# A change to a kernel

A Trainium2 kernel in raw Bass. Each change is traced through the code before it is run; then its result is given, and at the end why.

## The inputs

From the reference program:

~~~python
D_MODEL = 1024
BATCH = 1
SEQ = 256
DEPTH = 2
CHUNK = 64
QBLK = 128
N_ATTN_HEADS = 8
ATTN_HEAD_DIM = 64
N_IDX_HEADS = 8
IDX_HEAD_DIM = 64
TOPK_MAX = 256
N_GLA_HEADS = 4
GLA_HEAD_K = 64
GLA_HEAD_V = 128
GLA_GATE_RANK = 16
GLA_GATE_TAU = 16.0
D_FF = 2816
PLE_DIM = 256
EPS = 1e-6
ATTN_W = N_ATTN_HEADS * ATTN_HEAD_DIM
IDX_Q_W = N_IDX_HEADS * IDX_HEAD_DIM
GLA_K_W = N_GLA_HEADS * GLA_HEAD_K
GLA_V_W = N_GLA_HEADS * GLA_HEAD_V
SPLIT_SIZES = (ATTN_W, ATTN_W, ATTN_W, IDX_Q_W, IDX_HEAD_DIM, N_IDX_HEADS,
               GLA_K_W, GLA_K_W, GLA_V_W, GLA_V_W, GLA_GATE_RANK, D_MODEL, D_MODEL)
W_IN = 5720
kernel_name = "hybrid_dsa_gla_macaron_ple"
_drawn_inputs = setup_inputs
def setup_inputs(seed: int = 0) -> dict:
    key = jax.random.key(seed)
    ks = jax.random.split(key, 24)
    nrm = lambda k, shape, fan: jax.random.normal(k, shape, jnp.float32) * (fan ** -0.5)
    gain = lambda k, shape: 1.0 + 0.01 * jax.random.normal(k, shape, jnp.float32)
    L = DEPTH
    return {
        "x": jax.random.normal(ks[0], (BATCH, SEQ, D_MODEL), jnp.float32),
        "p": jax.random.normal(ks[1], (DEPTH, BATCH, SEQ, PLE_DIM), jnp.float32),
        "w_in": nrm(ks[2], (L, D_MODEL, W_IN), D_MODEL),
        "gla_gate_w2": nrm(ks[3], (L, GLA_GATE_RANK, GLA_K_W), GLA_GATE_RANK),
        "gla_gate_b": 0.1 * jax.random.normal(ks[4], (L, GLA_K_W), jnp.float32),
        "gla_norm": gain(ks[5], (L, GLA_HEAD_V)),
        "w_branch_a": nrm(ks[6], (L, ATTN_W, D_MODEL), ATTN_W),
        "w_branch_b": nrm(ks[7], (L, GLA_V_W, D_MODEL), GLA_V_W),
        "w_out": nrm(ks[8], (L, D_MODEL, D_MODEL), D_MODEL),
        "norm_ff1": gain(ks[9], (L, D_MODEL)),
        "norm_mix": gain(ks[10], (L, D_MODEL)),
        "norm_ff2": gain(ks[11], (L, D_MODEL)),
        "norm_ple": gain(ks[12], (L, D_MODEL)),
        "ff1_w_gate": nrm(ks[13], (L, D_MODEL, D_FF), D_MODEL),
        "ff1_w_up": nrm(ks[14], (L, D_MODEL, D_FF), D_MODEL),
        "ff1_w_down": nrm(ks[15], (L, D_FF, D_MODEL), D_FF),
        "ff2_w_gate": nrm(ks[16], (L, D_MODEL, D_FF), D_MODEL),
        "ff2_w_up": nrm(ks[17], (L, D_MODEL, D_FF), D_MODEL),
        "ff2_w_down": nrm(ks[18], (L, D_FF, D_MODEL), D_FF),
        "ple_w_proj": nrm(ks[19], (L, PLE_DIM, D_MODEL), PLE_DIM),
        "ple_w_gate": nrm(ks[20], (L, D_MODEL, D_MODEL), D_MODEL),
        "norm_final": gain(ks[21], (D_MODEL,)),
    }
def setup_inputs(seed=0):
    import zlib
    import numpy as np
    out = dict(_drawn_inputs(seed))
    spreads = {}
    factors = {'gla_gate_b': 3.043,
     'gla_norm': 8.0,
     'norm_ff1': 4.909,
     'norm_mix': 3.511,
     'norm_ff2': 8.0,
     'norm_ple': 8.0,
     'norm_final': 5.49}
    for name, (base, spread) in spreads.items():
        noise = np.random.default_rng([zlib.crc32(name.encode()), seed]).standard_normal(out[name].shape)
        drawn = base * np.exp(spread * noise) if base else spread * noise
        out[name] = __import__('jax').numpy.asarray(drawn.astype(out[name].dtype))
    for name, factor in factors.items():
        out[name] = (out[name] * factor).astype(out[name].dtype)
    return out
~~~

## The kernel

This version passes the check below. Parts that the changes do not touch are left out, as marked.

~~~python
from contextlib import ExitStack
import numpy as np
import concourse.bass as bass
from concourse import mybir
F32 = mybir.dt.float32
F32R = mybir.dt.float32r
ACT = mybir.ActivationFunctionType
ALU = mybir.AluOpType
AX_X = mybir.AxisListType.X
P = 128
EPS = 1e-6
N_FF = 11
FF1 = 0
MIX = 3 * N_FF
AV, SMALL, IQ, GQ, GK, AQ, AK, GV, GR = MIX, MIX + 2, MIX + 3, MIX + 5, MIX + 6, MIX + 7, MIX + 9, MIX + 11, MIX + 13
MGA, MGB, BRA, BRB, WOUT = MIX + 15, MIX + 19, MIX + 23, MIX + 25, MIX + 27
FF2 = WOUT + 4
PROJ = FF2 + 3 * N_FF
PGATE = PROJ + 1
CHUNKS = PGATE + 4
DOWN = 2 * N_FF
WOUT_BANKS = (6, 1, 4, 6)
DOWN_BANKS = (4, 6, 4, 6)
LAST_TILES = (5, 7)
UP_BANKS = (6, 7, 0, 1, 2, 3)
SLOTS = 3
T = 256
D = 1024
LO_PLACE = 128
MOVING_PLACE = 192
BEFORE_HB = 96
TURNS = CHUNKS // SLOTS
assert CHUNKS % SLOTS == 0
COL = dict(aq=0, ak=512, av=1024, iq=1536, ik=2048, iw=2112, gq=2120, gk=2376, gv=2632, gr=3144, ga=3656,
           mga=3672, mgb=4696)
GA_ROW = 8
JOBS = ["av0", "av1", "small", "iq0", "iq1", "wi"] + [f"sc{j}" for j in range(8)] + [
    "gq", "gk", "glog", "aq0", "aq1", "ak0", "ak1", "gv0", "gv1", "kdT", "lg0", "lg1", "gr0", "gr1", "U0", "U1"]
for _j in range(7):
    JOBS += [f"mg{_j}", f"pT{_j}", f"lv{_j}0", f"lv{_j}1"]
    JOBS += [f"lg{_j + 2}", f"lg{_j + 3}"] if _j in (0, 2, 4) else []
    JOBS += [f"oa{_j // 2 - 1}"] if _j in (2, 4, 6) else []
JOBS += ["mg7", "pT7", "go0", "go1", "oa3", "go2", "go3", "ya0", "ya1", "gT0", "gT1", "ya2", "ya3",
         "yb0", "yb1", "yb2", "yb3"]
MIX_BANKS = 8
BANK_OF = {j: i % MIX_BANKS for i, j in enumerate(JOBS[:JOBS.index("mg0")])}
# ... lines 47 to 49 left out
INDEX_OF = {j: sum(1 for i in JOBS[:n] if BANK_OF[i] == BANK_OF[j]) for n, j in enumerate(JOBS)}
PER_BANK = [sum(1 for j in JOBS if BANK_OF[j] == b) for b in range(MIX_BANKS)]
LAST_IN_BANK = [[j for j in JOBS if BANK_OF[j] == b][-1] for b in range(MIX_BANKS)]
BY_CHUNK = ("small", "iq", "gq", "gk", "aq", "ak", "av", "gv", "gr", "mg")
FILLED_JOBS = [j for j in JOBS if not j.startswith(BY_CHUNK) and j not in ("ya1", "ya3", "yb1", "yb3")]
FILLS = [sum(1 for j in FILLED_JOBS if BANK_OF[j] == b) for b in range(MIX_BANKS)]
FILL_OF = {j: sum(1 for i in FILLED_JOBS[:n + 1] if BANK_OF[i] == BANK_OF[j]) for n, j in enumerate(FILLED_JOBS)}
STEPS = [(qt, r, m) for qt in range(2) for m in range(2) for r in range(2)]
REPLACED = -3.3e38
INADMISSIBLE = -2.9e38
FAR = -1e30
VECTOR_STEPS, SCALAR_STEPS, POOL_STEPS = 65, 8, 14
def hybrid_trunk(nc, a, out):
    L_N = a["gla_gate_w2"].shape[0]
    with ExitStack() as ctx:
        def sb(name, shape, dt=F32):
            line = 16
            held = ctx.enter_context(nc.sbuf_tensor(name, [*shape[:-1], -(-shape[-1] // line) * line], dt))
            return held[(slice(None),) * (len(shape) - 1) + (slice(0, shape[-1]),)]
        def sem(name):
            return ctx.enter_context(nc.semaphore(name))
        psum = ctx.enter_context(nc.psum_tensor("psum", [P, 8, 512], F32))
        bank = [psum[:, b, :] for b in range(8)]
# ... lines 73 to 75 left out
        w_hi = sb("w_hi", [P, SLOTS, 2048], F32R)
        sb("before_w_lo", [P, LO_PLACE // 4])
        w_lo = sb("w_lo", [P, SLOTS, 2048], F32R)
        sb("before_hA", [P, (MOVING_PLACE - LO_PLACE) % 512 // 4])
        hA = [sb(f"hA_{part}", [P, 8, T], F32R) for part in ("hi", "lo")]
        small_hi = sb("small_hi", [P, 4, 512], F32R)
        small_lo = sb("small_lo", [P, 4, 512], F32R)
        gates = sb("gates", [P, 16, T])
        consts = sb("consts", [P, P + 6 * 64 + 512])
        silu = sb("silu", [P, 512])
        hidden = sb("hidden", [P, 2, 512])
        rb = sb("rb", [P, T])
        total = sb("total", [P, T])
        diag = sb("diag", [P, 2, P])
        ones = sb("ones", [P, P])
        w2 = sb("w2", [24, 256])
        gnorm = sb("gnorm", [P, P])
        gate_a, gate_b = gates[:, 0:8, :], gates[:, 8:16, :]
        gate_sum, gate_act, up_sum, gated_up = (gates[:, 2 * i:2 * i + 2, :] for i in range(4))
        oa_hi, oa_lo = (b[:, 2:4, :].rearrange("p c n -> p (c n)").rearrange("p (k t) -> p k t", t=T)
                        for b in (small_hi, small_lo))
        obT_hi, obT_lo = (b[:, 0:2, :].rearrange("p c n -> p (c n)").rearrange("p (k t) -> p k t", t=T)
                          for b in (small_hi, small_lo))
        pT_hi_, pT_lo_ = (b[:, 2, :].rearrange("p (k t) -> p k t", t=T) for b in (small_hi, small_lo))
        zg = silu
# ... lines 101 to 112 left out
        wi = sb("wi", [P, 2, 8])
# ... lines 114 to 122 left out
        with ExitStack() as over:
            over.enter_context(nc.sbuf_tensor("before_hB", [P, BEFORE_HB], F32))
            hB = [over.enter_context(nc.sbuf_tensor(f"hB_{part}", [P, 8, T], F32R)) for part in ("hi", "lo")]
            hid = [over.enter_context(nc.sbuf_tensor(f"hid_{part}", [P, 22, T], F32R)) for part in ("hi", "lo")]
# ... lines 127 to 132 left out
        iqT = sb("iqT", [P, 4, T])
        ikT = sb("ikT", [P, 2, T])
# ... lines 135 to 155 left out
        def both(t):
            return t.unsqueeze(1).to_broadcast([P, 2, t.shape[-1]])
        def high(pair):
            return psum[:, pair:pair + 2, 0:T]
# ... lines 160 to 162 left out
        chunk_done = [sem(f"chunk_done{s}") for s in range(SLOTS)]
        half_landed = sem("half_landed")
        piece_hi = sem("piece_hi")
        piece_lo = sem("piece_lo")
        next_hi = sem("next_hi")
        next_lo = sem("next_lo")
        const_landed = sem("const_landed")
        masks_landed = sem("masks_landed")
        gain_landed = sem("gain_landed")
        x_landed = [sem(f"x_landed{i}") for i in range(2)]
        layer_landed = sem("layer_landed")
        p_landed = sem("p_landed")
        w2_zeroed = sem("w2_zeroed")
        half_ready = sem("half_ready")
        ones_ready = sem("ones_ready")
        x_done = sem("x_done")
        h_hi_ready = sem("h_hi_ready")
        h_ready = sem("h_ready")
        sq_done = sem("sq_done")
        sq_added = sem("sq_added")
        sums_done = sem("sums_done")
# ... lines 184 to 208 left out
        drained = [sem(f"drained{b}") for b in range(MIX_BANKS)]
# ... lines 210 to 234 left out
        pe_ticks, dve_ticks, pool_ticks, sp_ticks = (sem(f"{e}_ticks") for e in ("pe", "dve", "pool", "sp"))
        START = 1
        def start_counts(eng, sems):
            for s in sems:
                eng.sem_inc(s, START)
        def wait_stands_alone(eng, ticks):
            eng.sem_inc(ticks, 1)
        def turn(L, n, g=0):
            return n % SLOTS, L * TURNS + n // SLOTS + g + 1
        def wait_drained(eng, L, job):
            eng.wait_ge(drained[BANK_OF[job]], L * PER_BANK[BANK_OF[job]] + INDEX_OF[job] + 1 + START)
        def wait_filled(eng, L, job):
            eng.wait_ge(filled[BANK_OF[job]], L * FILLS[BANK_OF[job]] + FILL_OF[job])
        def wait_free(eng, L, job):
            eng.wait_ge(drained[BANK_OF[job]], L * PER_BANK[BANK_OF[job]] + INDEX_OF[job] + START)
        def of_norm(L, k, pair):
            return (L * 4 + k) * 4 + pair
        def piece(i):
            return slice(512 * i, 512 * i + 512)
        block = ctx.enter_context(nc.Block())
        @block.sync
        def _(sp):
            def chunk(L, n):
                s, t = turn(L, n)
                if L or n >= SLOTS:
                    sp.wait_ge(lo_ready[s], t - 1 + START)
                    wait_stands_alone(sp, sp_ticks)
                at = L * CHUNKS + n
                sp.dma_start(raw[:, s, :], a["weights"][at]).then_inc(landed[s], 16)
            def layer(L, last):
                sp.wait_ge(h_ready, of_norm(L, 0, 4))
                sp.wait_ge(w2_zeroed, 1)
                wait_stands_alone(sp, sp_ticks)
                sp.dma_start(gains[:, 1:5, :], a["gains"][L, :, 1:5, :]).then_inc(layer_landed, 16)
                sp.dma_start(w2[GA_ROW:GA_ROW + 16, :], a["gla_gate_w2"][L]).then_inc(layer_landed, 16)
                sp.dma_start(gbias[:, :], a["gla_gate_b"][L].rearrange("(c p) -> p c", p=P),
                             allow_slow_non_contiguous=True).then_inc(layer_landed, 16)
                sp.dma_start(gnorm[:, :], a["gla_norm"][L].rearrange("(o n) -> o n", o=1).to_broadcast([P, P])
                             ).then_inc(layer_landed, 16)
                for n in range(SLOTS, CHUNKS if last else CHUNKS + SLOTS):
                    chunk(L, n)
                    if n == FF2 + 8:
                        sp.wait_ge(hidden_lo, L * 22 + 12)
                        wait_stands_alone(sp, sp_ticks)
                        sp.dma_start(p_in, a["p"][L]).then_inc(p_landed, 16)
            for i in range(2):
                sp.dma_start(x[:, 4 * i:4 * i + 4, :], a["x"][:, 4 * i:4 * i + 4, :]).then_inc(x_landed[i], 16)
                if i == 0:
                    sp.dma_start(gains[:, 0, :], a["gains"][0, :, 0, :]).then_inc(gain_landed, 16)
                half = slice(1024 * i, 1024 * i + 1024)
                sp.dma_start(raw[:, 0, half], a["weights"][0, :, half]).then_inc(landed[0] if i else half_landed, 16)
            chunk(0, 1)
            chunk(0, 2)
            sp.dma_start(ident, a["consts"][:, 0:P]).then_inc(const_landed, 16)
            sp.dma_start(consts[:, P:], a["consts"][:, P:]).then_inc(masks_landed, 16)
            for L in range(L_N - 1):
                layer(L, False)
            layer(L_N - 1, True)
            for i in range(4):
                sp.wait_ge(out_ready, i + 1)
                sp.dma_start(out[:, 2 * i:2 * i + 2, :], final[:, 2 * i:2 * i + 2, :]).then_inc(stored, 16)
            sp.wait_ge(stored, 64)
        @block.tensor
        def _(pe):
            def operands(L, n, g=0):
                s, t = turn(L, n, g)
                pe.wait_ge(lo_ready[s], t + START)
                return s
            def three(o, lh, ll, rh, rl, start, stop):
                pe.matmul(o, lh, rh, start=start, stop=False)
                pe.matmul(o, ll, rh, start=False, stop=False)
                return pe.matmul(o, lh, rl, start=False, stop=stop)
            def by_columns(s, o, h, columns=(0, 1)):
                wh, wl = (w[:, s, :].rearrange("p (k n) -> p k n", n=256) for w in (w_hi, w_lo))
                for c in columns:
                    for k in range(8):
                        mm = three(o[:, c * T:(c + 1) * T], wh[:, k, c * P:(c + 1) * P], wl[:, k, c * P:(c + 1) * P],
                                   h[0][:, k, :], h[1][:, k, :], k == 0, k == 7)
                return mm
            def pairs(s, first, h, c, ks):
                wh, wl = (w[:, s, :].rearrange("p (k n) -> p k n", n=256) for w in (w_hi, w_lo))
                for k in ks:
                    mm = three(bank[first + c][:, 0:T], wh[:, k, c * P:(c + 1) * P], wl[:, k, c * P:(c + 1) * P],
                               h[0][:, k, :], h[1][:, k, :], k == 0, k == 7)
                return mm
            def by_pairs(s, first, h):
                pairs(s, first, h, 0, range(8))
                pairs(s, first, h, 1, range(8)).then_inc(chunk_done[s], 1)
            def by_tokens(s, o, h, ks, first, last, ahead=None):
                wh, wl = (w[:, s, :].rearrange("p (k n) -> p k n", n=512) for w in (w_hi, w_lo))
                for i, k in enumerate(ks):
                    if ahead is not None:
                        ahead(k)
                    for t in range(2):
                        mm = three(o(t), h[0][:, k, t * P:(t + 1) * P], h[1][:, k, t * P:(t + 1) * P],
                                   wh[:, i, :], wl[:, i, :], first and i == 0, last and i == len(ks) - 1)
                return mm.then_inc(chunk_done[s], 1)
            def token_sums(L, k, b):
                pe.wait_ge(sq_added, of_norm(L, k, 4) + START)
                for t in range(2):
                    mm = pe.matmul(bank[b][:, T + t:T + t + 1], total[:, t * P:(t + 1) * P], ones[:, 0:1], start=True, stop=True)
                mm.then_inc(sums_done, 1)
            def spread(L, k, b):
                pe.wait_ge(diag_done, L * 4 + k + 1)
                pe.matmul(bank[b][:, 0:T], ones[:, :], diag[:, :, :].rearrange("p a t -> p (a t)"), start=True, stop=True
                          ).then_inc(rb_sum, 1)
            def ffn(L, off, f, h):
                F = L * 22 + f * 11
# ... lines 343 to 381 left out
                for c in range(N_FF):
                    s = operands(L, off + DOWN + c)
                    wh, wl = (w[:, s, :].rearrange("p (u n) -> p u n", n=256) for w in (w_hi, w_lo))
                    for u in range(8):
# ... lines 386 to 396 left out
                        if k == 21 and m < 3:
                            mm.then_inc(acc_ready, 1)
                    mm.then_inc(chunk_done[s], 1)
            def mix(L):
                def done(mm, name):
                    mm.then_inc(filled[BANK_OF[name]], 1)
                def chunk(n, name):
                    s = operands(L, n)
                    wait_free(pe, L, name)
                    by_columns(s, bank[BANK_OF[name]], hA).then_inc(chunk_done[s], 1)
                    return s
                def scores(qT_, kT_, name, j):
                    qt, _, m = STEPS[j]
                    nk = P * (qt + 1)
                    for r in range(2):
                        wait_free(pe, L, f"{name}{j + r}")
                    for i in range(2):
                        for r in range(2):
                            rows = slice(64 * r, 64 * r + 64)
                            mm = pe.matmul(bank[BANK_OF[f"{name}{j + r}"]][:, i * nk:(i + 1) * nk], qT_[rows, 2 * m + i, qt * P:(qt + 1) * P],
                                           kT_(rows, 2 * m + i, nk), start=True, stop=True)
                            if i:
                                done(mm, f"{name}{j + r}")
                for t in range(2):
                    wait_free(pe, L, f"av{t}")
                def tiles_ready(k):
                    if k % 2 == 0:
                        pe.wait_ge(h_ready, of_norm(L, 1, k // 2 + 1))
                av = lambda t: bank[BANK_OF[f"av{t}"]]
                by_tokens(operands(L, AV), av, hA, range(0, 4), True, False, tiles_ready)
                token_sums(L, 1, 6)
                by_tokens(operands(L, AV + 1), av, hA, range(4, 8), False, True, tiles_ready)
                spread(L, 1, 6)
                chunk(SMALL, "small")
                chunk(IQ, "iq0")
                chunk(IQ + 1, "iq1")
                wait_drained(pe, L, "small")
                wait_free(pe, L, "wi")
                pe.wait_ge(const_landed, 16)
                for t in range(2):
                    mm = pe.transpose(bank[BANK_OF["wi"]][:, t * P:(t + 1) * P], ikT[:, 1, t * P:(t + 1) * P], ident)
                done(mm, "wi")
                for j in range(0, 8, 2):
                    if j < 4:
                        wait_drained(pe, L, f"iq{j // 2}")
                    scores(iqT, lambda rows, hp, nk: ikT[rows, 0, 0:nk], "sc", j)
                chunk(GQ, "gq")
                chunk(GK, "gk")
                pe.wait_ge(layer_landed, (L + 1) * 64)
                wait_free(pe, L, "glog")
                for c in range(2):
                    mm = pe.matmul(bank[BANK_OF["glog"]][:, c * T:(c + 1) * T], w2[:, c * P:(c + 1) * P], ikT[0:24, 1, :],
                                   start=True, stop=True)
                done(mm, "glog")
                for i in range(2):
                    chunk(AQ + i, f"aq{i}")
                for i in range(2):
                    chunk(AK + i, f"ak{i}")
                def logits(j):
                    scores(qT, lambda rows, hp, nk: kT[rows, hp, 0:nk], "lg", j)
                for n, c in [(GV, "gv"), (GR, "gr")]:
# ... lines 458 to 473 left out
                for b, chunks in enumerate(((0, 2), (1,))):
# ... lines 475 to 485 left out
                    done(mm, f"U{b}")
                def turn_prob(j):
                    qt, r, m = STEPS[j]
                    name = f"pT{j}"
                    pe.wait_ge(prob_ready, L * 8 + j + 1)
                    wait_free(pe, L, name)
                    nb = qt + 1
                    for i in range(2):
                        for kt in range(nb):
                            q = i * nb + kt
                            mm = pe.transpose(bank[BANK_OF[name]][:, q * P:(q + 1) * P],
                                              prob[:, j % 2, i * nb * P + kt * P:i * nb * P + (kt + 1) * P], ident)
                    done(mm, name)
# ... lines 499 to 513 left out
                def level(l):
                    if l:
                        pe.wait_ge(lev_ready, L * 8 + 2 + l)
                    kk, qq = (gkT, gqT) if l == 0 else (klev, qlev)
                    for hh in range(2):
                        wait_free(pe, L, f"lv{l}{hh}")
                    for q in range(4):
                        for hh in range(2):
                            rows = slice(64 * hh, 64 * hh + 64)
                            cols, qs = P, qq[rows, q * P:(q + 1) * P]
                            if l:
                                cols, qs = 64, qs.rearrange("p (n w) -> p n w", w=1 << l)[:, :, 1 << l - 1:1 << l]
                            mm = pe.matmul(bank[BANK_OF[f"lv{l}{hh}"]][:, q * cols:(q + 1) * cols], kk[rows, q * P:(q + 1) * P],
                                           qs, start=True, stop=True)
                            if q == 3:
                                done(mm, f"lv{l}{hh}")
                for j in range(7):
                    chunk(MGA + j, f"mg{j}")
                    if j == 0:
                        wait_drained(pe, L, "av1")
                    level(j)
                    turn_prob(j)
                    if j in (0, 2, 4):
                        logits(j + 2)
                    if j in (2, 4, 6):
                        attend(j // 2 - 1)
                chunk(MGA + 7, "mg7")
                turn_prob(7)
                def gla_out(t):
                    for hh in range(2):
                        wait_free(pe, L, f"go{2 * t + hh}")
# ... lines 545 to 565 left out
                def turn_gla():
                    for t in range(2):
                        name = f"gT{t}"
                        wait_drained(pe, L, f"go{2 * t}")
                        wait_drained(pe, L, f"go{2 * t + 1}")
                        if BANK_OF[name] != BANK_OF[f"go{2 * t + 1}"]:
                            wait_free(pe, L, name)
                        for h in range(4):
                            mm = pe.transpose(bank[BANK_OF[name]][:, h * P:(h + 1) * P], go[:, t, h * P:(h + 1) * P], ident)
                        done(mm, name)
# ... lines 576 to 670 left out
        def _(act):
            steps = [0]
            def step(L, ins):
                ins.then_inc(scalar_step, 1)
                steps[0] += 1
                act.wait_ge(scalar_step, L * SCALAR_STEPS + steps[0])
            def split(L, n, g=0):
                s, t = turn(L, n, g)
                act.wait_ge(landed[s], t * 16)
                act.wait_ge(chunk_done[s], t - 1 + START)
                act.activation(w_hi[:, s, :], raw[:, s, :], ACT.Copy).then_inc(hi_ready[s], 1)
            def chunk_products(L, n, g=0):
                s, t = turn(L, n, g)
                act.wait_ge(chunk_done[s], t + START)
            def squares(L, k, m):
                act.wait_ge(sq_added, of_norm(L, k, m) + START)
                act.activation(squared[:, :, :], x[:, 2 * m:2 * m + 2, :], ACT.Square).then_inc(sq_done, 1)
            def take_pair(L, k, m, h, squares_too=True):
                if k:
                    act.wait_ge(x_done, L * 16 + 4 * (k - 1) + m + 1)
                if k == 1 and m == 0:
                    act.wait_ge(layer_landed, (L + 1) * 64)
                for c in (2 * m, 2 * m + 1):
                    dst = final[:, c, :] if h is None else h[0][:, c, :]
                    ins = act.activation(dst, x[:, c, :], ACT.Copy, scale=gains[:, k, c:c + 1])
                ins.then_inc(h_hi_ready, 1)
                if squares_too:
                    squares(L, k, m)
            def split_pieces(L, n):
                s, t = turn(L, n)
                act.wait_ge(landed[s], t * 16)
                act.wait_ge(chunk_done[s], t - 1 + START)
                for i in range(4):
                    act.activation(w_hi[:, s, piece(i)], raw[:, s, piece(i)], ACT.Copy).then_inc(piece_hi if i < 3 else hi_ready[s], 1)
            def take_rb(L, k, b):
                act.wait_ge(rb_sum, L * 4 + k + 1)
                act.activation(rb[:, :], bank[b][:, 0:T], ACT.Copy).then_inc(rb_ready, 1)
            def ffn(L, off, f, k, h):
                F = L * 22 + f * 11
                for g in range(N_FF):
# ... lines 711 to 717 left out
                    act.wait_ge(hidden_done, F + g + 1)
                    act.activation(hid[0][:, 2 * g:2 * g + 2, :], gated_up, ACT.Copy).then_inc(hidden_hi, 1)
                for c in range(N_FF):
                    n = off + DOWN + c
# ... lines 722 to 724 left out
                    if f == 1 and c == 0:
                        act.wait_ge(p_landed, (L + 1) * 16)
                        act.activation(small_hi[:, 2, :], p_in, ACT.Copy).then_inc(p_hi, 1)
            def take(L, job, dst, func=ACT.Copy, scale=1.0, n=512):
                act.activation(dst, bank[BANK_OF[job]][:, 0:n], func, scale=scale).then_inc(drained[BANK_OF[job]], 1)
            def flat(t):
                return t.rearrange("p a b -> p (a b)")
            def mix(L):
# ... lines 733 to 736 left out
                for t in range(2):
                    take(L, f"av{t}", v[:, t, :], scale=rstd[:, t:t + 1])
                split(L, MIX + 5)
                for i in range(2):
                    chunk_products(L, IQ + i)
                    take(L, f"iq{i}", flat(iqT[:, 2 * i:2 * i + 2, :]))
                    if i == 0:
                        split(L, MIX + 6)
                wait_filled(act, L, "wi")
                act.activation(wi[:, :, :], bank[BANK_OF["wi"]][:, 0:2 * P].rearrange("p (t c) -> p t c", t=2)[:, :, 0:8], ACT.Copy,
                               scale=float(64 ** -0.5 * 8 ** -0.5)).then_inc(drained[BANK_OF["wi"]], 1)
                split(L, MIX + 7)
                for j in range(8):
                    nk = P * (STEPS[j][0] + 1)
                    wait_filled(act, L, f"sc{j}")
                    if j >= 2:
                        act.wait_ge(scores_added, L * 8 + j - 1)
                    take(L, f"sc{j}", relu[:, j % 2, 0:2 * nk], ACT.Relu, n=2 * nk)
                split(L, MIX + 8)
                split(L, MIX + 9)
                wait_filled(act, L, "glog")
                act.wait_ge(layer_landed, (L + 1) * 64)
                zb = bank[BANK_OF["glog"]]
                act.activation(zg[:, 0:T], zb[:, 0:T], ACT.Identity, bias=gbias[:, 0:1])
                act.activation(zg[:, T:2 * T], zb[:, T:2 * T], ACT.Identity, bias=gbias[:, 1:2]).then_inc(drained[BANK_OF["glog"]], 1)
                wait_drained(act, L, "glog")
                step(L, act.activation(decay_abs, zg[:, :], ACT.Abs))
                step(L, act.activation(decay_ln, decay_abs, ACT.Exp, scale=-1.0))
# ... lines 765 to 786 left out
                def exps(j):
                    nk = P * (STEPS[j][0] + 1)
                    act.wait_ge(logit_ready, L * 8 + j + 1)
                    if j >= 2:
                        wait_filled(act, L, f"pT{j - 2}")
                    for i in range(2):
                        ins = act.activation(prob[:, j % 2, i * nk:(i + 1) * nk], relu[:, j % 2, i * nk:(i + 1) * nk], ACT.Exp,
                                             scale=r_eighth[:, STEPS[j][0]:STEPS[j][0] + 1], bias=nmx[:, j % 2, i:i + 1], accum_out=psums[:, j % 2, i:i + 1])
                    ins.then_inc(prob_exp, 1)
# ... lines 796 to 801 left out
                def round_oa(n):
                    qt, _, m = STEPS[2 * n]
                    wait_filled(act, L, f"oa{n}")
                    act.activation(oa_hi[:, 2 * m:2 * m + 2, qt * P:(qt + 1) * P],
                                   bank[BANK_OF[f"oa{n}"]][:, 0:2 * P].rearrange("p (i q) -> p i q", i=2),
                                   ACT.Copy).then_inc(oa_hi_ready, 1)
                def take_prob(j):
                    nk = P * (STEPS[j][0] + 1)
                    wait_filled(act, L, f"pT{j}")
                    if j >= 2 and j % 2 == 0:
                        wait_filled(act, L, f"oa{j // 2 - 1}")
                    take(L, f"pT{j}", probT[j % 2][:, 0:2 * nk], n=2 * nk)
                    if j >= 2 and j % 2 == 0:
                        round_oa(j // 2 - 1)
# ... lines 816 to 889 left out
            def layer(L, last):
                ffn(L, FF1, 0, 1, hA)
                mix(L)
                ffn(L, FF2, 1, 3, hA)
                embed(L, last)
                assert steps[0] == SCALAR_STEPS, steps
                steps[0] = 0
# ... lines 897 to 899 left out
            for m in range(4):
# ... lines 901 to 904 left out
                act.wait_ge(landed[0] if m // 2 else half_landed, 16)
                act.activation(w_hi[:, 0, piece(m)], raw[:, 0, piece(m)], ACT.Copy).then_inc(piece_hi if m < 3 else hi_ready[0], 1)
            squares(0, 0, 0)
            act.wait_ge(landed[1], 16)
            for i in range(4):
                act.activation(w_hi[:, 1, piece(i)], raw[:, 1, piece(i)], ACT.Copy).then_inc(next_hi if i < 3 else hi_ready[1], 1)
                if i % 2:
                    squares(0, 0, i // 2 + 1)
# ... lines 913 to 918 left out
        def _(pool):
            steps = [0]
            def step(L, ins):
                ins.then_inc(pool_step, 1)
                steps[0] += 1
                pool.wait_ge(pool_step, L * POOL_STEPS + steps[0])
            def root(L, out_, done):
                pool.tensor_tensor(out_, out_, half_neg[:, 0:out_.shape[1]], ALU.pow).then_inc(done, 1)
            def norm(L, k, pairs=4):
                for m in range(pairs):
                    pool.wait_ge(sq_done, of_norm(L, k, m + 1))
                    if m == 0:
                        pool.tensor_tensor(total[:, :], squared[:, 0, :], squared[:, 1, :], ALU.add).then_inc(sq_added, 1)
                    else:
                        pool.wait_ge(sq_added, of_norm(L, k, m) + START)
                        step(L, pool.tensor_tensor(total[:, :], total[:, :], squared[:, 0, :], ALU.add))
                        pool.tensor_tensor(total[:, :], total[:, :], squared[:, 1, :], ALU.add).then_inc(sq_added, 1)
                pool.wait_ge(mean_done, L * 4 + k + 1)
                pool.tensor_tensor(rstd[:, :], mean[:, :], half_neg[:, 0:2], ALU.pow).then_inc(rstd_done, 1)
            start_counts(pool, [sq_added])
            pool.memset(w2[:, :], 0.0).then_inc(w2_zeroed, 1)
            pool.memset(ones[:, :], 1.0).then_inc(ones_ready, 1)
            pool.memset(half_neg[:, :], -0.5).then_inc(half_ready, 1)
            pool.wait_ge(half_ready, 1)
            norm(0, 0)
            before = steps[0]
            def layer(L, last):
                norm(L, 1)
                pool.wait_ge(gla_exp, L * 9 + 3)
                wait_drained(pool, L, "gk")
                pool.tensor_tensor(klev[:, :], gkT[:, :], lev[:, :], ALU.mult).then_inc(lev_ready, 1)
                pool.tensor_tensor(qdec[:, :], gqT[:, :], qdec[:, :], ALU.mult).then_inc(lev_ready, 1)
                for j in range(7):
                    if j < 6:
                        pool.wait_ge(gla_exp, L * 9 + 4 + j)
                        wait_filled(pool, L, f"lv{j}1" if j else "kdT")
                        pool.tensor_tensor(klev[:, :], gkT[:, :], lev[:, :], ALU.mult)
                        pool.tensor_tensor(qlev[:, :], gqT[:, :], lev[:, :], ALU.mult).then_inc(lev_ready, 1)
                    if j:
                        for hh in range(2):
                            wait_drained(pool, L, f"lv{j}{hh}")
                            if j >= 2:
                                pool.wait_ge(masked_added, L * 12 + 2 * (j - 2) + hh + 1)
                            at = amat[:, hh, :].rearrange("p (n w) -> p n w", w=1 << j)[:, :, 1 << j - 1:1 << j]
                            pool.tensor_tensor(at, at, masked[:, hh, 0:256].rearrange("p (n w) -> p n w", w=1 << j - 1), ALU.add
                                               ).then_inc(masked_added, 1)
                for t in range(2):
                    pool.wait_ge(gss_done, L * 4 + 2 * t + 2)
                    wait_stands_alone(pool, pool_ticks)
                    gr = grstd[:, 4 * t:4 * t + 4]
                    step(L, pool.tensor_scalar(gr, gss[:, 4 * t:4 * t + 4], 1.0 / P, EPS, ALU.mult, ALU.add))
                    root(L, gr, grstd_done)
                norm(L, 2)
                norm(L, 3)
                norm(L, 4, 3 if last else 4)
                assert steps[0] == POOL_STEPS + before - last, steps
                steps[0] = before
# ... lines 976 to 979 left out
        def _(dve):
            steps = [0]
            def step(L, ins):
                ins.then_inc(vector_step, 1)
                steps[0] += 1
                dve.wait_ge(vector_step, L * VECTOR_STEPS + steps[0])
            def split(L, n, g=0):
                s, t = turn(L, n, g)
                dve.wait_ge(hi_ready[s], t)
                dve.tensor_tensor(w_lo[:, s, :], raw[:, s, :], w_hi[:, s, :].bitcast(F32), ALU.subtract).then_inc(lo_ready[s], 1)
            def chunk_products(L, n, g=0):
                s, t = turn(L, n, g)
                dve.wait_ge(chunk_done[s], t + START)
            def split_pieces(L, n):
                s, t = turn(L, n)
                for i in range(4):
                    if i < 3:
                        dve.wait_ge(piece_hi, (L + 1) * 3 + i + 1)
                    else:
                        dve.wait_ge(hi_ready[s], t)
                    dve.tensor_tensor(w_lo[:, s, piece(i)], raw[:, s, piece(i)], w_hi[:, s, piece(i)].bitcast(F32), ALU.subtract
                                      ).then_inc(piece_lo if i < 3 else lo_ready[s], 1)
            def rest_pair(L, k, m, h):
                dve.wait_ge(h_hi_ready, of_norm(L, k, m + 1))
                for c in (2 * m, 2 * m + 1):
                    ins = dve.scalar_tensor_tensor(out=h[1][:, c, :], in0=x[:, c, :], scalar=gains[:, k, c:c + 1],
                                                   in1=h[0][:, c, :].bitcast(F32), op0=ALU.mult, op1=ALU.subtract)
                ins.then_inc(h_ready, 1)
            def add_half(L, m, first):
                xs = x[:, 2 * m:2 * m + 2, :]
                dve.scalar_tensor_tensor(out=xs, in0=high(first), scalar=0.5, in1=xs, op0=ALU.mult, op1=ALU.add
                                         ).then_inc(x_done, 1)
            def mean_square(L, k, b):
                dve.wait_ge(sums_done, L * 4 + k + 1)
                dve.tensor_scalar(mean[:, :], bank[b][:, T:T + 2], 1.0 / D, EPS, ALU.mult, ALU.add).then_inc(mean_done, 1)
                dve.wait_ge(rstd_done, L * 4 + k + 1)
                dve.tensor_tensor(diag[:, :, :], both(ident), rstd[:, :].unsqueeze(2).to_broadcast([P, 2, P]), ALU.mult
                                  ).then_inc(diag_done, 1)
            def products(q):
                return high(2 * q) if q < 2 else tiles(UP_BANKS[(q - 2) % 6])
            def ffn(L, off, f, k, h):
                F = L * 22 + f * 11
# ... lines 1022 to 1055 left out
            def tiles(b):
                return bank[b].rearrange("p (c t) -> p c t", t=T)
            def two_tiles(job):
                return tiles(BANK_OF[job])
            def take(L, job, dst):
                dve.tensor_tensor(dst, two_tiles(job), both(rb), ALU.mult).then_inc(drained[BANK_OF[job]], 1)
            def top_k(L, qt, halfway=None):
                nk = P * (qt + 1)
                sc = score[:, qt, 0:nk]
                step(L, dve.memset(score[0:64, qt, nk - 64:nk], INADMISSIBLE))
                for eight in range(8):
                    if eight == 4 and halfway is not None:
                        halfway()
                    wait_stands_alone(dve, dve_ticks)
                    step(L, dve.max(top8[:, :], sc))
                    wait_stands_alone(dve, dve_ticks)
                    step(L, dve.match_replace(sc, top8[:, :], sc, REPLACED))
                dve.tensor_scalar(selbias[:, qt, 0:nk], sc, -3.0e38, FAR, ALU.is_ge, ALU.mult).then_inc(selected, 1)
            def mix(L):
                dve.wait_ge(masks_landed, 16)
                split(L, MIX + 3)
                dve.wait_ge(rstd_done, L * 4 + 2)
                for r, factor in ((r_eighth, 0.125), (r_less, -0.125), (r_half, 0.5)):
                    dve.tensor_scalar(r[:, :], rstd[:, :], factor, None, ALU.mult)
                split(L, MIX + 4)
                dve.wait_ge(rb_ready, L * 4 + 2)
                chunk_products(L, SMALL)
                take(L, "small", ikT[:, :, :])
                split(L, MIX + 5)
                split(L, MIX + 6)
                split(L, MIX + 7)
                wait_drained(dve, L, "wi")
                for j in range(8):
                    qt, r, m = STEPS[j]
                    nk = P * (qt + 1)
                    wait_drained(dve, L, f"sc{j}")
                    for i in range(2):
                        h = 2 * (2 * m + i) + r
# ... lines 1094 to 1107 left out
                dve.scalar_tensor_tensor(out=gqT[:, :].rearrange("p (c t) -> p c t", t=T), in0=two_tiles(name), scalar=0.125, in1=both(rb),
                                         op0=ALU.mult, op1=ALU.mult).then_inc(drained[BANK_OF[name]], 1)
                split(L, MIX + 8)
                top_k(L, 0)
# ... lines 1112 to 1120 left out
                def distance(width, at):
                    b = bcum[:, :].rearrange("p (n w) -> p n w", w=width)
                    ref = b[:, :, at:at + 1].to_broadcast([P, 512 // width, width])
                    dve.tensor_tensor(dist[:, :].rearrange("p (n w) -> p n w", w=width), b, ref, ALU.subtract).then_inc(lev_dist, 1)
                def take_first_keys():
                    chunk_products(L, AK)
                    take(L, "ak0", kT[:, 0:2, :])
                    split(L, MIX + 12)
# ... lines 1129 to 1151 left out
                def normalise(j):
                    nk = P * (STEPS[j][0] + 1)
                    dve.wait_ge(prob_exp, L * 8 + j + 1)
                    step(L, dve.reciprocal(rsum[:, j % 2, :], psums[:, j % 2, :]))
                    for i in range(2):
                        pr = prob[:, j % 2, i * nk:(i + 1) * nk]
                        ins = dve.tensor_scalar(pr, pr, rsum[:, j % 2, i:i + 1], None, ALU.mult)
                    ins.then_inc(prob_ready, 1)
# ... lines 1160 to 1186 left out
                def rest_oa(n):
                    qt, _, m = STEPS[2 * n]
                    dve.wait_ge(oa_hi_ready, L * 4 + n + 1)
                    at = (slice(0, P), slice(2 * m, 2 * m + 2), slice(qt * P, (qt + 1) * P))
                    dve.tensor_tensor(oa_lo[at], bank[BANK_OF[f"oa{n}"]][:, 0:2 * P].rearrange("p (i q) -> p i q", i=2),
                                      oa_hi[at].bitcast(F32), ALU.subtract).then_inc(drained[BANK_OF[f"oa{n}"]], 1)
# ... lines 1193 to 1239 left out
                def gate_branch(c, i, gate):
                    name = f"{c}{i}"
                    if i % 2:
                        chunk_products(L, (BRA if c == "ya" else BRB) + i // 2)
                    else:
                        wait_filled(dve, L, name)
                    dve.wait_ge(mix_tanh, L * 8 + (i if c == "ya" else i + 4) + 1)
                    g = gate[:, 2 * i:2 * i + 2, :]
                    dve.scalar_tensor_tensor(out=g, in0=g, scalar=1.0, in1=high(BANK_OF[name]) if name == "ya0" else two_tiles(name),
                                             op0=ALU.add, op1=ALU.mult).then_inc(drained[BANK_OF[name]], 1)
                def flat_(t):
                    return t.rearrange("p a b -> p (a b)")
# ... lines 1252 to 1301 left out
                def rest_tile(c):
                    dve.wait_ge(h_hi_ready if c else tile_hi, of_norm(L, 4, 4) if c else (L + 1))
                    return dve.scalar_tensor_tensor(out=hB[1][:, 6 + c, :], in0=x[:, 6 + c, :], scalar=gains[:, 4, 6 + c:7 + c],
                                                    in1=hB[0][:, 6 + c, :].bitcast(F32), op0=ALU.mult, op1=ALU.subtract)
# ... lines 1306 to 1330 left out
            def layer(L, last):
                ffn(L, FF1, 0, 1, hA)
                mix(L)
                ffn(L, FF2, 1, 3, hA)
                embed(L, last)
                assert steps[0] == VECTOR_STEPS, steps
                steps[0] = 0
# ... lines 1338 to 1366 left out
def constants():
    s, t = np.arange(P)[:, None], np.arange(P)[None, :]
    parts = [s == t]
    for level in range(1, 7):
        b = 1 << level
        parts.append(((s // b == t // b) & (s % b < b // 2))[:, np.arange(P) % b >= b // 2])
    parts.append(np.broadcast_to(np.arange(512) % 64 != 0, (P, 512)))
    return np.ascontiguousarray(np.concatenate(parts, axis=1).astype(np.float32))
def weight_chunks(w, L):
    def columns(m, c0, n=256):
        return m.reshape(8, P, -1)[:, :, c0:c0 + n].transpose(1, 0, 2)
    def rows(m, k0, cols, c0=0):
        k = 2048 // cols
        return m.reshape(-1, P, m.shape[-1])[k0:k0 + k, :, c0:c0 + cols].transpose(1, 0, 2)
    def ffn(name):
        gate, up, down = (w[f"{name}_w_{part}"][L] for part in ("gate", "up", "down"))
        out = []
        for g in range(N_FF):
            out += [columns(gate, 256 * g), columns(up, 256 * g)]
        units = down.reshape(22, P, 4, 256).transpose(2, 0, 1, 3).reshape(88, P, 256)
        return out + [units[8 * c:8 * c + 8].transpose(1, 0, 2) for c in range(N_FF)]
    w_in = w["w_in"][L]
    small = [columns(w_in, COL["ik"], 64), columns(w_in, COL["ik"], 72), columns(w_in, COL["ga"], 120)]
    mix = [rows(w_in, 4 * i, 512, COL["av"]) for i in range(2)] + [np.concatenate(small, axis=2)]
    for c, n in [("iq", 2), ("gq", 1), ("gk", 1), ("aq", 2), ("ak", 2)]:
        mix += [columns(w_in, COL[c] + 256 * i) for i in range(n)]
    for c in ("gv", "gr"):
        mix += [rows(w_in, 4 * i, 512, COL[c]) for i in range(2)]
    mix += [columns(w_in, COL["mga"] + 256 * i) for i in range(8)]
    for name in ("w_branch_a", "w_branch_b"):
        mix += [rows(w[name][L], 0, 512, 512 * i) for i in range(2)]
    mix += [columns(w["w_out"][L], 256 * i) for i in range(4)]
    ple = [rows(w["ple_w_proj"][L], 0, 1024)] + [columns(w["ple_w_gate"][L], 256 * i) for i in range(4)]
    return [c.reshape(P, 2048) for c in ffn("ff1") + mix + ffn("ff2") + ple]
NORMS = ["norm_ff1", "norm_mix", "norm_ff2", "norm_ple"]
WEIGHTS = ["w_in", "w_branch_a", "w_branch_b", "w_out", "ff1_w_gate", "ff1_w_up", "ff1_w_down", "ff2_w_gate", "ff2_w_up",
           "ff2_w_down", "ple_w_proj", "ple_w_gate"]
def norm_gains(inputs, layers):
    rows = [np.asarray(inputs[name])[L] for L in range(layers) for name in NORMS] + [np.asarray(inputs["norm_final"])]
    held = np.stack([np.stack(rows[4 * L:4 * L + 5]) for L in range(layers)])
    return held.reshape(layers, 5, 8, P).transpose(0, 3, 1, 2)
def kernel(**inputs):
# ... lines 1409 to 1419 left out
    args = {name: nc.dram_tensor(f"in_{name}", v.shape, F32, kind="ExternalInput").ap() for name, v in arrays.items()}
    out = nc.dram_tensor("out", arrays["x"].shape, F32, kind="ExternalOutput").ap()
# ... lines 1422 to 1425 left out
~~~

## The check

Each version is built for the chip and then run in the instruction-level simulator with its race detector on. The run must end, and the outputs must be finite and agree with the reference within bounds. A version can fail by a data race, a semaphore race, a deadlock, NaN or inf, wrong values, a read of memory that it has not written, or a refusal by the build. The simulator fills memory that was never written with NaN and refuses most reads of bytes that still belong to an earlier tile. The race detector takes semaphore waits and drains, with what follows from them, as order. Queue order serves between TensorE's matmuls and transposes, except in the row-tile case below; on another engine it does not order a compute instruction's write after an earlier compute instruction's read, whatever the distance. It also counts as data races, when nothing orders them, two engines on one PSUM bank and 32-partition quadrant, reads included; two matmuls from different row tiles of one tiling mode into one bank and quadrant; and two Pool instructions in which different Q7 cores both read or both write the same 16 partitions, the cores being counted from each operand's start partition. A wait on an engine's compute instruction covers its earlier compute instructions. Most reads of SBUF or PSUM bytes last written under another tensor's name are refused, padding included.

## Change 1, to the kernel above

~~~diff
--- before.py
+++ after.py
@@ -33,7 +33,7 @@
 assert CHUNKS % SLOTS == 0
 COL = dict(aq=0, ak=512, av=1024, iq=1536, ik=2048, iw=2112, gq=2120, gk=2376, gv=2632, gr=3144, ga=3656,
            mga=3672, mgb=4696)
-GA_ROW = 8
+IW_ROW, GA_ROW, GATE_END = 64, 72, 88
 JOBS = ["av0", "av1", "small", "iq0", "iq1", "wi"] + [f"sc{j}" for j in range(8)] + [
     "gq", "gk", "glog", "aq0", "aq1", "ak0", "ak1", "gv0", "gv1", "kdT", "lg0", "lg1", "gr0", "gr1", "U0", "U1"]
 for _j in range(7):
@@ -88,7 +88,7 @@
         total = sb("total", [P, T])
         diag = sb("diag", [P, 2, P])
         ones = sb("ones", [P, P])
-        w2 = sb("w2", [24, 256])
+        w2 = sb("w2", [P, 256])
         gnorm = sb("gnorm", [P, P])
         gate_a, gate_b = gates[:, 0:8, :], gates[:, 8:16, :]
         gate_sum, gate_act, up_sum, gated_up = (gates[:, 2 * i:2 * i + 2, :] for i in range(4))
@@ -171,6 +171,7 @@
         gain_landed = sem("gain_landed")
         x_landed = [sem(f"x_landed{i}") for i in range(2)]
         layer_landed = sem("layer_landed")
+        keys_copied = sem("keys_copied")
         p_landed = sem("p_landed")
         w2_zeroed = sem("w2_zeroed")
         half_ready = sem("half_ready")
@@ -266,12 +267,16 @@
                 sp.wait_ge(w2_zeroed, 1)
                 wait_stands_alone(sp, sp_ticks)
                 sp.dma_start(gains[:, 1:5, :], a["gains"][L, :, 1:5, :]).then_inc(layer_landed, 16)
-                sp.dma_start(w2[GA_ROW:GA_ROW + 16, :], a["gla_gate_w2"][L]).then_inc(layer_landed, 16)
+                sp.dma_start(w2[GA_ROW:GATE_END, :], a["gla_gate_w2"][L]).then_inc(layer_landed, 16)
                 sp.dma_start(gbias[:, :], a["gla_gate_b"][L].rearrange("(c p) -> p c", p=P),
                              allow_slow_non_contiguous=True).then_inc(layer_landed, 16)
                 sp.dma_start(gnorm[:, :], a["gla_norm"][L].rearrange("(o n) -> o n", o=1).to_broadcast([P, P])
                              ).then_inc(layer_landed, 16)
                 for n in range(SLOTS, CHUNKS if last else CHUNKS + SLOTS):
+                    if n == SMALL + 6:
+                        wait_drained(sp, L, "small")
+                        wait_stands_alone(sp, sp_ticks)
+                        sp.dma_start(ikT[64:128, 0, :], ikT[0:64, 1, :]).then_inc(keys_copied, 16)
                     chunk(L, n)
                     if n == FF2 + 8:
                         sp.wait_ge(hidden_lo, L * 22 + 12)
@@ -427,7 +432,12 @@
                 token_sums(L, 1, 6)
                 by_tokens(operands(L, AV + 1), av, hA, range(4, 8), False, True, tiles_ready)
                 spread(L, 1, 6)
-                chunk(SMALL, "small")
+                s = operands(L, SMALL)
+                wait_free(pe, L, "small")
+                wh, wl = (w[:, s, 0:1024].rearrange("p (k n) -> p k n", n=P) for w in (w_hi, w_lo))
+                for k in range(8):
+                    mm = three(bank[BANK_OF["small"]][:, 0:T], wh[:, k, :], wl[:, k, :], hA[0][:, k, :], hA[1][:, k, :], k == 0, k == 7)
+                mm.then_inc(chunk_done[s], 1)
                 chunk(IQ, "iq0")
                 chunk(IQ + 1, "iq1")
                 wait_drained(pe, L, "small")
@@ -436,16 +446,17 @@
                 for t in range(2):
                     mm = pe.transpose(bank[BANK_OF["wi"]][:, t * P:(t + 1) * P], ikT[:, 1, t * P:(t + 1) * P], ident)
                 done(mm, "wi")
+                pe.wait_ge(keys_copied, (L + 1) * 16)
                 for j in range(0, 8, 2):
                     if j < 4:
                         wait_drained(pe, L, f"iq{j // 2}")
-                    scores(iqT, lambda rows, hp, nk: ikT[rows, 0, 0:nk], "sc", j)
+                    scores(iqT, lambda rows, hp, nk: ikT[rows, 0 if rows.start else 1, 0:nk], "sc", j)
                 chunk(GQ, "gq")
                 chunk(GK, "gk")
                 pe.wait_ge(layer_landed, (L + 1) * 64)
                 wait_free(pe, L, "glog")
                 for c in range(2):
-                    mm = pe.matmul(bank[BANK_OF["glog"]][:, c * T:(c + 1) * T], w2[:, c * P:(c + 1) * P], ikT[0:24, 1, :],
+                    mm = pe.matmul(bank[BANK_OF["glog"]][:, c * T:(c + 1) * T], w2[IW_ROW:GATE_END, c * P:(c + 1) * P], ikT[IW_ROW:GATE_END, 1, :],
                                    start=True, stop=True)
                 done(mm, "glog")
                 for i in range(2):
@@ -531,8 +542,8 @@
                     chunk(MGA + j, f"mg{j}")
                     if j == 0:
                         wait_drained(pe, L, "av1")
+                    turn_prob(j)
                     level(j)
-                    turn_prob(j)
                     if j in (0, 2, 4):
                         logits(j + 2)
                     if j in (2, 4, 6):
@@ -743,7 +754,7 @@
                     if i == 0:
                         split(L, MIX + 6)
                 wait_filled(act, L, "wi")
-                act.activation(wi[:, :, :], bank[BANK_OF["wi"]][:, 0:2 * P].rearrange("p (t c) -> p t c", t=2)[:, :, 0:8], ACT.Copy,
+                act.activation(wi[:, :, :], bank[BANK_OF["wi"]][:, 0:2 * P].rearrange("p (t c) -> p t c", t=2)[:, :, IW_ROW:GA_ROW], ACT.Copy,
                                scale=float(64 ** -0.5 * 8 ** -0.5)).then_inc(drained[BANK_OF["wi"]], 1)
                 split(L, MIX + 7)
                 for j in range(8):
@@ -936,7 +947,7 @@
                 pool.wait_ge(mean_done, L * 4 + k + 1)
                 pool.tensor_tensor(rstd[:, :], mean[:, :], half_neg[:, 0:2], ALU.pow).then_inc(rstd_done, 1)
             start_counts(pool, [sq_added])
-            pool.memset(w2[:, :], 0.0).then_inc(w2_zeroed, 1)
+            pool.memset(w2[IW_ROW:GATE_END, :], 0.0).then_inc(w2_zeroed, 1)
             pool.memset(ones[:, :], 1.0).then_inc(ones_ready, 1)
             pool.memset(half_neg[:, :], -0.5).then_inc(half_ready, 1)
             pool.wait_ge(half_ready, 1)
@@ -1080,7 +1091,8 @@
                 split(L, MIX + 4)
                 dve.wait_ge(rb_ready, L * 4 + 2)
                 chunk_products(L, SMALL)
-                take(L, "small", ikT[:, :, :])
+                name = "small"
+                dve.tensor_tensor(ikT[:, 1, :], bank[BANK_OF[name]][:, 0:T], rb[:, :], ALU.mult).then_inc(drained[BANK_OF[name]], 1)
                 split(L, MIX + 5)
                 split(L, MIX + 6)
                 split(L, MIX + 7)
@@ -1386,8 +1398,8 @@
         units = down.reshape(22, P, 4, 256).transpose(2, 0, 1, 3).reshape(88, P, 256)
         return out + [units[8 * c:8 * c + 8].transpose(1, 0, 2) for c in range(N_FF)]
     w_in = w["w_in"][L]
-    small = [columns(w_in, COL["ik"], 64), columns(w_in, COL["ik"], 72), columns(w_in, COL["ga"], 120)]
-    mix = [rows(w_in, 4 * i, 512, COL["av"]) for i in range(2)] + [np.concatenate(small, axis=2)]
+    small = np.concatenate([columns(w_in, COL["ik"], 72), columns(w_in, COL["ga"], 56)], axis=2).reshape(P, 1024)
+    mix = [rows(w_in, 4 * i, 512, COL["av"]) for i in range(2)] + [np.concatenate([small, np.zeros_like(small)], axis=1)]
     for c, n in [("iq", 2), ("gq", 1), ("gk", 1), ("aq", 2), ("ak", 2)]:
         mix += [columns(w_in, COL[c] + 256 * i) for i in range(n)]
     for c in ("gv", "gr"):
~~~

### Trace

1. Hunks in order.
- Constants: `IW_ROW, GA_ROW, GATE_END = 64, 72, 88`.
- `w2` grows from 24 to 128 partitions.
- New semaphore `keys_copied`.
- SP: the `gla_gate_w2` DMA goes to `w2[72:88]`; at n = SMALL + 6 a new DMA copies `ikT[0:64, 1]` to `ikT[64:128, 0]`.
- PE: "small" becomes one 128-column group into bank columns 0:256.
- PE: wait on `keys_copied`; new plane index in `scores`; glog operands at partitions 64:88.
- PE: `turn_prob(j)` moves ahead of `level(j)`.
- ACT: `wi` reads columns 64:72.
- Pool: the memset covers `w2[64:88]`.
- DVE: the drain of "small" writes `ikT[:, 1, :]` only.
- Host: the chunk is 1024 weight columns plus 1024 zeros.

2. Numbers. MIX = 33, SMALL = 35, SMALL + 6 = 41, CHUNKS = 102, TURNS = 34. `BANK_OF` is index mod 8: small 2, iq0 3, iq1 4, wi 5, sc0 6, sc1 7, sc2 0, sc3 1, sc4 2, glog 0. `w2` keeps 256 fp32 per partition, so no SBUF address moves.

3. Does the layout agree between host and chip? `columns(ik, 72)` takes w_in columns 2048:2120 (ik 64, iw 8). `columns(ga, 56)` takes 3656:3712 (ga 16, 40 spare). Together that is 128 per k, and [P, 8, 128] reshapes to 1024, matching `"p (k n) -> p k n", n=P` on `0:1024`. The partitions of `ikT[:, 1]` hold ik at 0:64, iw at 64:72 and ga at 72:88. After the transpose iw lies in columns 64:72, which ACT reads. In glog, rows 64:72 meet zeros of `w2` and rows 72:88 meet the gate weights. The values line up.

4. Who writes each byte read? `three(...)` writes bank 2 columns 0:256 with `k == 0` as start, and DVE reads only `[:, 0:T]`. The transposes read `ikT[:, 1]`, written whole by DVE. In `scores`, r = 0 has `rows.start` 0 and reads `ikT[0:64, 1]`; r = 1 reads `ikT[64:128, 0]`, written by the new DMA under the name `ikT`. In the changed lines `ikT[0:64, 0]` is neither written nor read. `w2[64:88]` is covered by the memset. No unwritten read arises.

5. Waits lost with `chunk(SMALL, "small")`: `operands`, `wait_free` and `then_inc(chunk_done[s], 1)`. All three are written again inline with s = 35 % 3 = 2, so the counts are unchanged.

6. Can the new SP wait close a cycle? At n = 41, L = 0, SP waits for `drained[2]` ≥ 0 + 0 + 1 + 1 = 2. Before that it issues chunk 40 (slot 1, t = 14), which needs `lo_ready[1]` ≥ 14, that is DVE's `split(L, MIX + 4)` of chunk 37. DVE does that split ahead of the drain of "small". The drain needs `rb_ready` and `chunk_done[2]`, both from PE work that stands before `pe.wait_ge(keys_copied, ...)`. Chunk 41 is first wanted by ACT's `split(L, MIX + 8)`, after the sc loop. The printed lines form no cycle. ACT lines 733 to 736 are left out.

7. Are the new waits unambiguous? The next increment of `drained[2]` is ACT's take of sc4, which follows PE's wait on `keys_copied`, which follows SP's wait. So the value 2 has one source. `keys_copied` carries one DMA per layer, with waits at 16 and 32. The second DMA follows layer 1's drain, which follows `chunk_done` from PE, and PE has by then passed the wait at 16. Each wait has a single meeting point.

8. Is `ikT` ordered? The DMA reads plane 1 after `wait_drained(sp, L, "small")`, and PE reads its output after `keys_copied`. In layer 1 the DMA overwrites `ikT[64:128, 0]`; the chain is layer 0 score matmuls, the later PE increment of `chunk_done[2]`, DVE's drain, SP's wait. DVE's layer 1 write of plane 1 against the layer 0 DMA read is ordered by `keys_copied`, then `chunk_done`. If `ikT` shares bytes with `hB` or `hid`, the same two chains bound the DMA on both sides.

9. Is the glog matmul legal and free of row-tile conflict? Both operands start at partition 64 with K = 24. The Trainium skill, "TensorE: Matmul & The Clock Gate", requires the tile position to match the operands' start partition at 0, 32, 64 or 96, and 64 qualifies. Both matmuls c = 0, 1 use the same row tile into bank 0. The earlier user sc2 is fenced off by `wait_free(pe, L, "glog")`. The memset of `w2` reaches PE through `w2_zeroed`, the SP DMA and `layer_landed` ≥ 64.

10. The swap of `turn_prob(j)` and `level(j)`. At j = 0 PE now waits for `prob_ready` ≥ 1 before filling lv00 and lv01. At j = 3 it waits for 4, with lg3 issued at j = 0; at j = 6 it waits for 7, with lg6 issued at j = 4. The logits therefore come first on PE each time. The new order equals the order in `JOBS` (mg, pT, lv, lv), so `wait_free` indices on a shared bank ascend with issue order. A deadlock would come if ACT or DVE waited on `lv{j}`, directly or through Pool, before `exps(j)` or `normalise(j)`. Those call sites and the banks after mg0 are left out, so this stays open.

11. Neighbours of the changed memset on Pool:
`pool.memset(w2[IW_ROW:GATE_END, :], 0.0).then_inc(w2_zeroed, 1)`
`pool.memset(ones[:, :], 1.0).then_inc(ones_ready, 1)`
`pool.memset(half_neg[:, :], -0.5).then_inc(half_ready, 1)`
The check counts cores from each operand's start partition. For `w2[64:88]`, core 0 writes partitions 64:80 and core 1 writes 80:88. `ones` is [P, P] from partition 0, so core 4 writes 64:80 and core 5 writes 80:96. Before the change `w2[0:24]` gave core 0 partitions 0:16 and core 1 partitions 16:24, the same cores as for `ones`.

12. Does anything order those two memsets? Only SP waits on `w2_zeroed`. Pool's first wait is `pool.wait_ge(half_ready, 1)`, after all three memsets. The Trainium skill, "GPSIMD Engine Reference", states that consecutive Pool instructions are no barrier between Q7 cores: a core begins the next instruction when its own share is done. Is the differing tensor an escape? The check's rule is worded on partitions, not bytes, and it includes pairs of reads, so it is not limited to overlapping data. Cores 0 and 4 both write partitions 64:80 with no order between them, which is a counted data race.

13. Weighing. The Pool pair of step 12 is present on every schedule and lies in the first two instructions of Pool's data work, long before the mix phase. The possible deadlock of step 10 rests on lines left out and would come later. No build refusal follows from the printed operands, and one more semaphore is small against the 256 on the core, of which some are reserved. The remaining doubt is whether the detector asks for overlapping bytes, in which case the version would likely pass. The forecast is a data race between the memset of `w2[64:88]` and the memset of `ones`.

Verdict before the run: it fails with a data race (chance of passing: 25 in 100).

### Result

The version failed with a data race.

~~~text
RaceCondition: Serialization hazard (Pool instruction with Q7 core 0 writing SBUF partitions 64-79 then Pool instruction with Q7 core 4 writing SBUF partitions 64-79): the earlier instruction is Pool instruction #5 and engine Pool is only synchronized with Pool instructions through #4 when the current instruction issues; two Q7 cores both reading, or both writing, the same 16 SBUF partitions at the same time can corrupt data and hang the Pool engine (seen on trn2 hardware). Make the Pool engine wait for the earlier instruction's completion before it issues the current one.
Earlier instruction:
I-12623 :  PL Memset out=[dt.float32@w2_set+16384:[[256, 24], [1, 256]]] mode=Const constant=0  update:S[w2_zeroed]++1
Current instruction:
I-12624 :  PL Memset out=[dt.float32@ones_set:[[128, 128], [1, 128]]] mode=Const constant=1065353216  update:S[ones_ready]++1
~~~

## Trying a fix

Steps 11 and 12 found this. The earlier instruction is the `w2` memset, whose start at partition 64 puts core 0 on 64-79; the current one is the `ones` memset, where core 4 writes them. Both should start at partition 0, so `w2` is zeroed whole.

~~~diff
--- before.py
+++ after.py
@@ -948,5 +948,5 @@
                 pool.tensor_tensor(rstd[:, :], mean[:, :], half_neg[:, 0:2], ALU.pow).then_inc(rstd_done, 1)
             start_counts(pool, [sq_added])
-            pool.memset(w2[IW_ROW:GATE_END, :], 0.0).then_inc(w2_zeroed, 1)
+            pool.memset(w2[:, :], 0.0).then_inc(w2_zeroed, 1)
             pool.memset(ones[:, :], 1.0).then_inc(ones_ready, 1)
             pool.memset(half_neg[:, :], -0.5).then_inc(half_ready, 1)
~~~

All 128 partitions of `w2` are now zeroed from partition 0, so each Q7 core keeps the same 16 partitions in this memset and in the one of `ones`. Rows 64:72 still get zeros, and the gate DMA still waits for `w2_zeroed`. No count or allocation changes. The remaining risk is a fault this one hid, chiefly the order of `turn_prob` and `level` against left-out ACT and DVE lines; the order in `JOBS` speaks for it. Chance of passing: 79 in 100.

The patched version passed the check.

The run confirms that an aligned start removes the reported pair and that no further fault stops the check; the patched version was not run on a chip. The patch cures the fault and adds no order: each Q7 core now writes its own 16 partitions in both memsets. It gives up the narrow memset, zeroing rows that glog never reads. A `pool.wait_ge(w2_zeroed, 1)` between the two memsets was another place to mend.

## Why change 1 failed

The deciding rule comes from the check: two Pool instructions in which different Q7 cores write the same 16 partitions need a completion wait or an explicit drain between them, whatever the tensors. Before the change no wait stood there either; `w2[:, :]` started at partition 0, which gave both memsets the same cores. The Trainium skill, "GPSIMD Engine Reference", agrees that consecutive Pool instructions are no barrier between cores, and the message reports corruption and hangs on trn2.

The trace in hindsight. Steps 11 and 12 decided it and hold. The result settles the doubt of step 13: the detector needs no overlapping bytes, since `w2` and `ones` are different tensors. The patched version keeps `turn_prob(j)` ahead of `level(j)`, and the deadlock left open in step 10 did not occur in the simulator. Steps 6 and 10 rested on left-out lines, and step 8 left unsettled whether `ikT` shares bytes with `hB` or `hid`; the passing run showed no fault there.

To carry over. When a change alters a Pool operand's start partition, or adds or reorders a Pool compute instruction, count the Q7 cores from each operand's start for that instruction and for the Pool instructions before and after it that no completion wait or drain separates from it. Where different cores both write or both read the same 16 partitions, even in different tensors, look for a completion wait or a drain, or align the starts so that the cores agree.
